# A change to a kernel

A Trainium2 kernel in raw Bass. Each change is traced through the code before it is run; then its result is given, and at the end why.

## The inputs

From the reference program:

~~~python
D_MODEL = 1024
BATCH = 1
SEQ = 256
DEPTH = 1
D_MIX = D_MODEL
HEAD_DIM = 64
RET_WIDTH = D_MIX // 2
SB_WIDTH = D_MIX - RET_WIDTH
N_RET_HEADS = RET_WIDTH // HEAD_DIM
N_SB_HEADS = SB_WIDTH // HEAD_DIM
RET_CHUNK = 128
SB_BLOCK = 128
ROPE_BASE = 10000.0
IN_COLS = 4 * RET_WIDTH + 3 * SB_WIDTH
N_KEYS = 128
N_EXPERTS = N_KEYS * N_KEYS
PEER_HEADS = 8
PEER_TOPK = 16
PEER_QDIM = 256
PEER_HALF = PEER_QDIM // 2
PEER_BLOCK = 128
EPS = 1e-6
N_ATTN_HEADS = 8
N_KV_GROUPS = 2
HEADS_PER_GROUP = N_ATTN_HEADS // N_KV_GROUPS
ATTN_WIDTH = N_ATTN_HEADS * HEAD_DIM
CONV_WIDTH = D_MODEL - ATTN_WIDTH
KV_WIDTH = N_KV_GROUPS * HEAD_DIM
N_BRANCH = 3
CMP_BLOCK = 32
CMP_STRIDE = 16
CMP_HIDDEN = 4 * HEAD_DIM
SEL_BLOCK = 64
SEL_TOPK = 16
WINDOW = 512
Q_BLOCK = 128
CONV_K = 3
D_FF = 4 * D_MODEL
IN_WIDTH = ATTN_WIDTH + 6 * KV_WIDTH + N_BRANCH * N_ATTN_HEADS + 3 * CONV_WIDTH
NEG = -1e30
FORCE_BONUS = 1e4
_drawn_inputs = setup_inputs
def setup_inputs(seed=0):
    out = dict(first_inputs(seed))
    for name, value in second_inputs(seed + 1).items():
        if name != "x":
            out[name + "_2"] = value
    return out
def setup_inputs(seed=0):
    import zlib
    import numpy as np
    out = dict(_drawn_inputs(seed))
    spreads = {}
    factors = {'g_mix_norm_2': 3.368,
     'g_q_2': 8.0,
     'g_k_2': 8.0,
     'b_cmp1_2': 8.0,
     'b_cmp2_2': 38.911,
     'g_out_2': 4.856,
     'g_ffn_norm_2': 4.425}
    for name, (base, spread) in spreads.items():
        noise = np.random.default_rng([zlib.crc32(name.encode()), seed]).standard_normal(out[name].shape)
        drawn = base * np.exp(spread * noise) if base else spread * noise
        out[name] = __import__('jax').numpy.asarray(drawn.astype(out[name].dtype))
    for name, factor in factors.items():
        out[name] = (out[name] * factor).astype(out[name].dtype)
    return out
~~~

## The kernel

This version passes the check below. Parts that the changes do not touch are left out, as marked.

~~~python
import itertools
from contextlib import ExitStack
import numpy as np
import concourse.bass as bass
from concourse import mybir
ALU = mybir.AluOpType
ACT = mybir.ActivationFunctionType
AX = mybir.AxisListType
F32 = mybir.dt.float32
F32R = mybir.dt.float32r
U32 = mybir.dt.uint32
I32 = mybir.dt.int32
P = 128
NB = 2
T = NB * P
D = 1024
KC = D // P
HD = 64
NH = 8
HW = NH * HD
CHUNK = 512
SLOT = KC * CHUNK
PARTS = 4
PART = SLOT // PARTS
RING = 2
# ... lines 26 to 28 left out
NKEY = 128
# ... lines 30 to 40 left out
NCMP = 15
CMPW = 32
CSTEP = 16
NPAIR = CMPW // 2
CF = 256
NG = 2
R = NH // NG
ZW = 2840
DFF = 4096
Z_Q, Z_KC, Z_VC, Z_KS, Z_VS, Z_KW, Z_VW, Z_G, Z_H, Z_C, Z_B = (
    0, 512, 640, 768, 896, 1024, 1152, 1280, 1304, 1816, 2328)
PAIRS = [(0, 0), (0, 1), (1, 1)]
# ... lines 53 to 58 left out
CONST = {}
def constants():
    i = np.arange(P)
    parts = {
# ... lines 63 to 67 left out
    dist = np.empty((P, NB, T))
# ... lines 69 to 79 left out
    parts["freq"] = np.tile(np.float32(10000.0) ** (-np.arange(half, dtype=np.float32) / np.float32(half)), (P, 1))
    parts["iota"] = np.tile(np.arange(NKEY), (P, 1))
    at, out = 0, []
# ... lines 83 to 105 left out
M_SHIFT, M_SCALE, M_SHIFT2, M_SCALE2 = 0, KC, 3 * KC, 4 * KC
G_1, G_2, G_MIX, G_OUT, G_FFN = range(5)
STREAM = (
# ... lines 109 to 133 stand in the diff
    def __call__(self, ins):
        self.n += 1
# ... lines 136 to 140 left out
def two_blocks(nc, a, out, stop=None):
    ctx = ExitStack()
    with ctx:
        def sb(name, shape, dt=F32):
            return ctx.enter_context(nc.sbuf_tensor(name, shape, dt))
        def sem(name):
            return ctx.enter_context(nc.semaphore(name))
# ... lines 148 to 150 left out
        h_tok = sb("h_tok", [P, NB, D])
# ... lines 152 to 168 left out
        st = sb("st", [P, 10, 16])
        cbias = sb("cbias", [P, 2, 2])
        w2 = sb("w2", [P, 2, 2, HD])
        b2 = sb("b2", [1, 2, HD])
        besti = sb("besti", [P, NB, 2, PH, PK], U32)
        gatec = sb("gatec", [P, NB, NH, 3])
        mx = sb("mx", [P, 2, NB, R])
        sm = sb("sm", [P, 2, NB, R])
        kcn = sb("kcn", [64, 2, HD])
        kcq = sb("kcq", [64, HD])
        kcst = sb("kcst", [64, 4])
        kcmpT = sb("kcmpT", [P, 64])
# ... lines 181 to 186 left out
        ps = ctx.enter_context(nc.psum_tensor("ps", [P, 8, 512], F32))
        psf = ps[:, :, :].rearrange("p b n -> p (b n)")
# ... lines 189 to 192 left out
        ident, ones = con("ident"), con("ones")
# ... lines 194 to 236 left out
        qT2 = arena[:, o:o + 1024].rearrange("p (c t) -> p c t", c=4)
        kT2 = arena[:, o + 1024:o + 2048].rearrange("p (r g t) -> p r g t", r=2, g=NG)
        kvA = arena[:, o + 2048:o + 3072].rearrange("p (v g t) -> p v g t", v=2, g=NG)
        blkT = arena[:, o + 3072:o + 4032].rearrange("p (v m c) -> p v m c", v=2, m=NPAIR)
        hdnT = arena[:, o + 4032:o + 4160].rearrange("p (f c) -> p f c", f=2)
        o += 4288
        ptile = arena[:, o:o + 3072].rearrange("p (k n) -> p k n", k=2)
        pT = arena[:, o + 3072:o + 4608].rearrange("p (k r t) -> p k r t", k=3, r=R)
        kdup = arena[:, o:o + 1024].rearrange("p (b r g u d) -> p b r g u d", b=NB, r=2, g=NG, u=2)
        o += 4608
        tmp = arena[:, o:o + 1024].rearrange("p (b n) -> p b n", b=NB)
        hdn_raw = arena[0:2 * NCMP, o:o + 2 * CF]
# ... lines 249 to 253 left out
        sh1 = h_tok[:, :, HW:D]
        sh2 = GATE2.rearrange("p (b n) -> p b n", b=NB)
        convw = late[:, 0:3 * HW].rearrange("p (k n) -> p k n", k=3)
        vbd = spare[:, 0:512].rearrange("p (g r d) -> p g r d", g=NG, r=R)
        pcmp = spare[:, 512:1024].rearrange("p (b h n) -> p b h n", b=NB, h=NH)
        pcT = spare[:, 1024:1536].rearrange("p (b g t) -> p b g t", b=NB, g=NG)
# ... lines 260 to 268 left out
        w_used = sem("w_used")
# ... lines 270 to 272 left out
        emptied_by = {"act": sem("emptied_by_act"), "dve": sem("emptied_by_dve")}
# ... lines 274 to 281 left out
        S = {n: sem(n) for n in names}
# ... lines 283 to 285 left out
        acts_landed = [sem(f"acts_landed{k}") for k in range(AHEAD)]
        block = ctx.enter_context(nc.Block())
# ... lines 288 to 294 stand in the diff
            first = j < ADA_FIRST
            if first:
# ... lines 297 to 305 left out
        def stands(eng, kind, j):
            n = NTH[kind, j]
            if kind in RAW:
                eng.wait_ge(w_used, RAW_BEFORE[n + 1])
            else:
                eng.wait_ge(parts_used, SPLIT_BEFORE[n + 1])
        def slot_left(eng, n):
            if STREAM[n][0] in RAW:
                eng.wait_ge(w_used, RAW_BEFORE[n + 1])
            else:
                eng.wait_ge(split_lo, SPLIT_BEFORE[n + 1])
        def part_of(kind, raw, u, cols=CHUNK):
            if kind in ("wq", "up"):
                return raw.rearrange("p (k n) -> p k n", n=CHUNK)[:, :, u * P:(u + 1) * P]
            part = raw[:, u * PART:(u + 1) * PART]
            return part.rearrange("p (k n) -> p k n", n=CHUNK)[:, :, 0:cols]
        def split_part(kind, v, u, cols=CHUNK):
# ... lines 323 to 330 stand in the diff
            return lambda k: gains[:, which, k:k + 1]
        def width(kind, j):
            return min(CHUNK, ZW - j * CHUNK) if kind == "win2" else CHUNK
        @block.sync
        def _(sp):
# ... lines 336 to 341 left out
            def weights(n):
                kind, j, _ = STREAM[n]
                slot = wring[:, n % RING, :]
# ... lines 345 to 358 left out
                else:
                    w = a[{"win": "w_in", "wout": "w_out", "wq": "w_query", "win2": "w_in2",
                           "wo": "w_o", "up": "w_up"}[kind]]
                    last = min((j + 1) * CHUNK, w.shape[1])
# ... lines 363 to 397 left out
            for u in range(2):
                sp.wait_ge(gates_stored[u], 16 * (T // 32))
# ... lines 400 to 405 left out
            for j in range(2, STEPS):
                weights(NTH["ex", j])
                if j + 2 >= AHEAD and j + 2 < STEPS:
                    sp.wait_ge(S["a_lo_ready"], (j + 3 - AHEAD) * PARTS)
# ... lines 410 to 417 left out
            sp.dma_start(late[:, 0:3 * HW], a["conv_w"].partition_broadcast(P)).then_inc(ld_late, 16)
# ... lines 419 to 425 left out
        def _(pe):
            def slot(n, inner):
# ... lines 428 to 438 stand in the diff
                    at = bank * 512 + GROUPS * j + g
                    mm = pe.matmul(psf[:, at:at + 1], sum_place[j][:, g * P:(g + 1) * P], ones[:, 0:1],
# ... lines 441 to 455 left out
            def split_landed(n, u):
                pe.wait_ge(split_lo, SPLIT_BEFORE[n] + u + 1)
            def token_part(kind, u, bank, cols):
                hi, lo = (split_part(kind, v, u, cols) for v in (w_hi, w_lo))
                for kk in range(2):
                    k = 2 * u + kk
                    for b in range(NB):
                        t = slice(b * P, (b + 1) * P)
                        o = ps[:, bank + b, 0:cols]
                        pe.matmul(o, hT_hi[:, k, t], hi[:, kk, :], start=(k == 0), stop=False)
                        pe.matmul(o, hT_hi[:, k, t], lo[:, kk, :], start=False, stop=False)
                        mm = pe.matmul(o, hT_lo[:, k, t], hi[:, kk, :], start=False, stop=(k == KC - 1))
                mm.then_inc(parts_used, 1)
            def column_part(bank, u):
                hi, lo = (v[:, u, :].rearrange("p (k n) -> p k n", n=P) for v in (w_hi, w_lo))
# ... lines 471 to 476 left out
            def row_part(u, first, last):
                hi, lo = (v[:, u, :].rearrange("p (s n) -> p s n", n=512) for v in (w_hi, w_lo))
# ... lines 479 to 486 left out
            def by_tokens(kind, j, rounds=None, parts=range(PARTS)):
                n = NTH[kind, j]
                bank = free_banks(n)
                for u in parts:
                    if rounds and u % 2 == 0:
# ... lines 492 to 497 stand in the diff
                for u in range(PARTS):
                    split_landed(n, u)
                    column_part(bank, u)
# ... lines 501 to 506 left out
            def turn_h(count, src, scale=lambda b, k: b):
                for b in range(NB):
                    pe.wait_ge(S["h_ready"], count - 1 + b)
# ... lines 510 to 518 left out
            def copied(r):
                pe.wait_ge(S["tr_copied_act"], r)
                pe.wait_ge(S["tr_copied_dve"], r)
            def head_scores(bank, b4):
                for n, (jb, ib) in enumerate(PAIRS):
                    for c in range(4):
                        lo = HD * b4
# ... lines 526 to 528 left out
            def head_values(bank, tile, v, b4):
                for hh in range(4):
                    col = (2 * hh + b4) * HD
# ... lines 532 to 645 left out
            for j in range(TURN_AFTER + 1, STEPS):
                n = NTH["dn", j]
                bank = free_banks(n)
# ... lines 649 to 654 left out
            pe.wait_ge(S["spread_out"], T // TT)
            for j in range(STEPS):
                for u in range(PARTS):
                    pe.wait_ge(S["a_lo_ready"], j * PARTS + u + 1)
# ... lines 659 to 666 stand in the diff
                    for b in range(NB):
                        at = 4 * 512 + (v * NG + g) * T + b * P
# ... lines 669 to 771 stand in the diff
                by_tokens("wo", j, 5 if j == 0 else None)
            turn_x(10)
            for half in range(2):
                h_stands(6, half)
            last = DFF // CHUNK - 1
            for j in range(last + 2):
                if j <= last:
                    by_columns("up", j)
                if j >= 1:
                    for u in range(PARTS):
                        pe.wait_ge(S["a_lo_ready"], (STEPS + j - 1) * PARTS + u + 1)
# ... lines 783 to 785 left out
        def _(act):
            own = Chain(act, act_own)
            def squares(b0, width, view, row):
                for b in range(NB):
                    act.activation(view(b)[1], view(b)[0], ACT.Square,
                                   accum_out=st[:, row, b0 + b:b0 + b + 1]).then_inc(S["sumsq"], 1)
            def add_squares(j, wait, count, junk):
                act.wait_ge(S[wait], count)
                cols = slice(j * CHUNK, (j + 1) * CHUNK)
                for b in range(NB):
                    act.activation(junk[:, b, 0:CHUNK], x_tok[:, b, cols], ACT.Square,
                                   accum_out=st[:, 0, NB * j + b:NB * j + b + 1]).then_inc(S["sumsq"], 1)
            def root(cols, src, dst, wait, count, done):
                act.wait_ge(S[wait], count)
# ... lines 800 to 803 left out
            def split(kind, j, acts=None, last=None, parts=range(PARTS)):
                n = NTH[kind, j]
                act.wait_ge(w_in_slot[n % RING], 16 * (n // RING + 1))
                for u in parts:
                    if acts is not None:
                        if last is not None:
                            act.wait_ge(parts_used, SPLIT_BEFORE[last] + u + 1)
                        act.copy(a_hi[:, u, :], acts[:, u, :]).then_inc(S["a_hi_ready"], 1)
                    if SPLIT_BEFORE[n]:
                        act.wait_ge(parts_used, SPLIT_BEFORE[n] + u + 1 - PARTS)
                    act.copy(split_part(kind, w_hi, u, width(kind, j)),
                             part_of(kind, wring[:, n % RING, :], u, width(kind, j))).then_inc(split_hi, 1)
# ... lines 816 to 918 left out
            def take_spread(turn):
# ... lines 920 to 925 left out
                act.copy(spread[u][:, :, e * TT:(e + 1) * TT],
                         psf[:, at:at + TT * NKEY].rearrange("p (t n) -> p n t", n=NKEY)).then_inc(S["spread_out"], 1)
# ... lines 928 to 931 left out
            for j in range(STEPS):
# ... lines 933 to 950 left out
                if j + 1 == TURN_AFTER - 2:
                    act.wait_ge(S["score_max"], NB)
                    act.activation(sel[:, :, 2, :], sel[:, :, 2, :], ACT.Exp).then_inc(S["exp_done"], 1)
# ... lines 954 to 958 left out
            for b in range(NB):
                act.wait_ge(S["x2_ready"], b + 1)
                act.activation(ptile[:, b, 0:D], x_tok[:, b, :], ACT.Square, accum_out=st[:, 0, b:b + 1])\
                    .then_inc(S["sumsq"], 1)
            root(NB, 1, 2, "var", 3, "std")
            h_round(4, gain=gain(G_MIX))
# ... lines 965 to 995 stand in the diff
                        src = src.unsqueeze(2).to_broadcast([P, NG, R, NCMP])
# ... lines 997 to 1039 stand in the diff
            h_round(5, gain=gain(G_OUT))
            split("wo", 1)
            for j in range(2):
# ... lines 1043 to 1047 left out
            for j in range(DFF // CHUNK + 1):
# ... lines 1049 to 1053 left out
                if j < DFF // CHUNK:
                    b0 = pair("up", j)
                    if j >= 2:
                        act.wait_ge(S["a_lo_ready"], (STEPS + j - 1) * PARTS)
# ... lines 1058 to 1060 left out
        def _(pool):
# ... lines 1062 to 1072 left out
            pool.wait_ge(emptied_by["act"], emptied_count("win", R_K))
            for b in range(NB):
# ... lines 1075 to 1082 left out
                pool.tensor_tensor(dst[:, :, 1, :], dst[:, :, 1, :], rot[1], ALU.add).then_inc(S["rot_ready"], 1)
# ... lines 1084 to 1088 left out
            pool.wait_ge(emptied_by["act"], emptied_count("win2", 4))
            u = z[:, :, Z_H:Z_H + HW]
            pool.tensor_tensor(u, z[:, :, Z_C:Z_C + HW], u, ALU.mult).then_inc(S["u_ready"], 1)
            pool.wait_ge(S["u_ready"], 1)
            for k, v in ((1, sh1), (2, sh2)):
                pool.dma_start(v[k:P, :, :], u[0:P - k, :, :]).then_inc(S["u_shifted"], 16)
# ... lines 1095 to 1101 stand in the diff
            own(pool.tensor_tensor(sh1, sh1, tap(1), ALU.mult))
# ... lines 1103 to 1108 stand in the diff
            own = Chain(dve, dve_own)
            def rstd(turn, n, width):
                dve.tensor_scalar(st[:, 1, 0:n], st[:, 0, 0:n], 1.0 / width, EPS, ALU.mult, ALU.add)\
# ... lines 1112 to 1114 left out
            def copy_round(r, dst):
                dve.wait_ge(S["tr_done"], r)
                dve.tensor_copy(dst, psf[:, 6 * 512:8 * 512]).then_inc(S["tr_copied_dve"], 1)
            def split(kind, j, acts=None, step=None, parts=range(PARTS)):
                n = NTH[kind, j]
                for u in parts:
                    if acts is not None:
                        act_rest(acts, u, step)
                    dve.wait_ge(split_hi, SPLIT_BEFORE[n] + u + 1)
                    hi, lo = (split_part(kind, v, u, width(kind, j)) for v in (w_hi, w_lo))
                    dve.tensor_tensor(lo, part_of(kind, wring[:, n % RING, :], u, width(kind, j)), hi, ALU.subtract)\
                        .then_inc(split_lo, 1)
# ... lines 1127 to 1425 left out
            dve.sem_inc(S["late_free"], 1)
            for n in range(next(placed), SPLIT_BEFORE[NTH["ex", 0]]):
                split("dn", STEPS - 1 - (SPLIT_BEFORE[NTH["ex", 0]] - 1 - n) // PARTS, parts=[n % PARTS])
            def weigh(j):
                act_j = acts_in[j % AHEAD].rearrange("p f (g t) -> p f g t", t=16)
                gates = gates_in[:, j // 2 % 2, :, (j % 2) * EF:(j % 2 + 1) * EF, :].rearrange("p g f t -> p f g t")
                dve.wait_ge(acts_landed[j % AHEAD], 16 * (j // AHEAD + 1))
                dve.wait_ge(gates_landed[j // 2 % 2], 16 * (j // 4 + 1))
                dve.tensor_tensor(act_j, act_j, gates, ALU.mult).then_inc(S["weighed"], 1)
            def act_rest(source, u, step):
                dve.wait_ge(S["a_hi_ready"], step * PARTS + (u + 1))
# ... lines 1437 to 1445 left out
            for b in range(NB):
                own(dve.tensor_tensor(h_tok[:, b, :], psf[:, 1024 * (2 + b):1024 * (3 + b)], GATE2, ALU.mult))
                dve.tensor_tensor(x_tok[:, b, :], x_tok[:, b, :], h_tok[:, b, :], ALU.add).then_inc(S["x2_ready"], 1)
            scales(3, NB, D, 8)
# ... lines 1450 to 1456 stand in the diff
            head_sums(4, zq, sqq)
            def key_sums(r):
# ... lines 1459 to 1472 stand in the diff
                for hi in range(2):
                    win = kvA[:, v, :, :].rearrange("p g (n m two) -> p two m g n", two=2, m=8)
                    code = peT[:, v, 8 * hi:8 * hi + 8].unsqueeze(2).unsqueeze(2).to_broadcast([P, 8, NG, NCMP])
# ... lines 1476 to 1486 stand in the diff
            dve.tensor_tensor(zq, zq, head_gain(3), ALU.mult)
            for r in range(2):
                spread_r = st[:, 9, 4 * r:4 * r + 4].rearrange("p (b g) -> p b g", b=NB)
                own(dve.tensor_tensor(zk[r], zk[r], spread_r.unsqueeze(3).to_broadcast([P, NB, NG, HD]), ALU.mult))
                for b in range(NB):
                    ins = dve.tensor_tensor(kdup[:, b, r, :, :, :],
                                            zk[r][:, b, :, :].unsqueeze(2).to_broadcast([P, NG, 2, HD]),
                                            small[:, 5 + r, :].unsqueeze(1).unsqueeze(1).to_broadcast([P, NG, 2, HD]),
# ... lines 1495 to 1518 stand in the diff
                    return dve.tensor_tensor(dst, src, c, ALU.mult)
                t = tmp[:, :, 0:coef.shape[2] * HD].rearrange("p b (h d) -> p b h d", d=HD)
                own(dve.tensor_tensor(t, src, c, ALU.mult))
                return dve.tensor_tensor(dst, dst, t, ALU.add)
            oh = heads(h_tok[:, :, 0:HW])
# ... lines 1524 to 1540 stand in the diff
                dve.wait_ge(S["kstd"], 1)
                own(dve.reciprocal(kcst[:, 3:4], kcst[:, 2:3]))
                own(dve.scalar_tensor_tensor(kcn[:, 0, :], kcn[:, 0, :], kcst[:, 3:4], small[0:64, 4, :],
                                             ALU.mult, ALU.mult))
                dve.tensor_copy(kcn[:, 1, :], kcn[:, 0, :]).then_inc(S["kcn_ready"], 1)
            def by_head(v):
                return v.rearrange("p (b h) n -> p b h n", b=NB)
            def compressed_scores():
                dve.wait_ge(S["cs_done"], 1)
# ... lines 1550 to 1556 stand in the diff
                own(dve.tensor_reduce(cst[:, 0, :], pcs, AX.X, ALU.max))
                dve.tensor_tensor(pcs, pcs, cst[:, 0, :].unsqueeze(2).to_broadcast([P, NB * NH, CSTEP]),
                                  ALU.subtract).then_inc(S["c_max"], 1)
            def compressed_weights():
                lo, hi = CONST["cmask"]
                mask = const[:, lo:hi].rearrange("p (b n) -> p b n", b=NB)
                dve.wait_ge(S["c_exp"], 1)
                dst = pcmp[:, :, :, 0:CSTEP]
                dve.tensor_tensor(dst, by_head(pcs), mask.unsqueeze(2).to_broadcast([P, NB, NH, CSTEP]), ALU.mult)\
                    .then_inc(S["c_ready"], 1)
                dve.wait_ge(S["c_ready"], 1)
                total, coef = (cst[:, k, :].rearrange("p (b h) -> p b h", b=NB) for k in (1, 2))
                own(dve.tensor_reduce(total, dst, AX.X, ALU.add))
                own(dve.tensor_scalar(total, total, 1e-30, None, ALU.max))
# ... lines 1571 to 1591 stand in the diff
            split("wo", 1)
            for j in range(2):
# ... lines 1594 to 1598 left out
                dve.sem_inc(emptied_by["dve"], 1)
                dve.sem_inc(S["x1_ready"], 1)
# ... lines 1601 to 1603 left out
            for j in range(DFF // CHUNK + 1):
# ... lines 1605 to 1608 left out
                if j < DFF // CHUNK:
                    t = uT[:, j % 2, :, :].rearrange("p f t -> p (f t)")
                    dve.wait_ge(emptied_by["act"], emptied_count("up", j))
# ... lines 1612 to 1665 left out
~~~

## The check

Each version is built for the chip and then run in the instruction-level simulator with its race detector on. The run must end, and the outputs must be finite and agree with the reference within bounds. A version can fail by a data race, a semaphore race, a deadlock, NaN or inf, wrong values, a read of memory that it has not written, or a refusal by the build. The simulator fills memory that was never written with NaN and refuses most reads of bytes that still belong to an earlier tile. The race detector takes semaphore waits and drains, with what follows from them, as order. Queue order serves between TensorE's matmuls and transposes, except in the row-tile case below; on another engine it does not order a compute instruction's write after an earlier compute instruction's read, whatever the distance. It also counts as data races, when nothing orders them, two engines on one PSUM bank and 32-partition quadrant, reads included; two matmuls from different row tiles of one tiling mode into one bank and quadrant; and two Pool instructions in which different Q7 cores both read or both write the same 16 partitions, the cores being counted from each operand's start partition. A wait on an engine's compute instruction covers its earlier compute instructions. Most reads of SBUF or PSUM bytes last written under another tensor's name are refused, padding included.

## Change 1, to the kernel above

~~~diff
--- before.py
+++ after.py
@@ -109,25 +109,31 @@
     [("win", j, "act") for j in WIN] + [("wout", j, "dve") for j in range(2)]
     + [("wq", j, "act") for j in range(4)] + [("dn", j, "act") for j in range(STEPS)]
     + [("ex", j, None) for j in range(STEPS)]
-    + [("win2", j, "act") for j in range(6)] + [("cmp", j, None) for j in range(2)]
+    + [("win2", j, "act") for j in range(3)] + [("cmp", j, None) for j in range(2)]
+    + [("win2", j, "act") for j in range(3, 6)]
     + [("wo", j, "dve") for j in range(2)]
     + [("up", 0, "act")]
     + [x for j in range(1, 8) for x in (("up", j, "act"), ("down", j - 1, None))] + [("down", 7, None)]
 )
 NTH = {(k, j): n for n, (k, j, _) in enumerate(STREAM)}
 def emptied():
-    found, count, place = {}, {"act": 0, "dve": 0}, 0
-    for n, (_, _, who) in enumerate(STREAM):
+    found, count, last = {}, {"act": 0, "dve": 0}, {0: None, 1: None}
+    pair = 0
+    for n, (kind, j, who) in enumerate(STREAM):
         if who:
             count[who] += 1
-            found[n] = (place, who, count[who])
-            place += 1
+            if kind != "win2" or j < 3:
+                pair = 1 - pair if found else 0
+            elif j == 3:
+                pair = PAIR_BESIDE
+            found[n] = (pair, who, count[who], last[pair])
+            last[pair] = (who, count[who])
     return found
+PAIR_BESIDE = 1
 RAW = ("cmp",)
 SPLIT_BEFORE = [sum(k not in RAW for k, _, _ in STREAM[:n]) * PARTS for n in range(len(STREAM) + 1)]
 RAW_BEFORE = [sum(k in RAW for k, _, _ in STREAM[:n]) for n in range(len(STREAM) + 1)]
 EMPTIED = emptied()
-BY_PLACE = {p: (who, c) for p, who, c in EMPTIED.values()}
 class Chain:
     def __init__(self, eng, sem):
         self.eng, self.sem, self.n = eng, sem, 0
@@ -288,7 +294,7 @@
         def emptied_count(kind, j):
             return EMPTIED[NTH[kind, j]][2]
         def pair(kind, j):
-            return 2 * (EMPTIED[NTH[kind, j]][0] % 2)
+            return 2 * EMPTIED[NTH[kind, j]][0]
         def ada_rows(j):
             return a["ada_w"][:, j * CHUNK:(j + 1) * CHUNK].rearrange("(k p) n -> p k n", p=P)
         def ada_landed(eng, j):
@@ -323,8 +329,6 @@
             if kind in ("wq", "up"):
                 return v[:, u, :].rearrange("p (k n) -> p k n", n=P)
             return v[:, u, :].rearrange("p (k n) -> p k n", n=CHUNK)[:, :, 0:cols]
-        def bank_set(i):
-            return 4 - 4 * (i % 2)
         def column(v, first):
             return lambda k: v[:, first + k:first + k + 1]
         def gain(which):
@@ -428,11 +432,10 @@
                 pe.wait_ge(w_in_slot[n % RING], 16 * (n // RING + 1))
                 return wring[:, n % RING, :].rearrange("p (k n) -> p k n", n=inner)
             def free_banks(n):
-                place = EMPTIED[n][0]
-                if place >= 2:
-                    who, count = BY_PLACE[place - 2]
-                    pe.wait_ge(emptied_by[who], count)
-                return 2 * (place % 2)
+                pair_of, _, _, before = EMPTIED[n]
+                if before:
+                    pe.wait_ge(emptied_by[before[0]], before[1])
+                return 2 * pair_of
             def ada_columns(j, bank):
                 pe.wait_ge(S["ada_summed"], summed(j))
                 for g in range(GROUPS):
@@ -492,6 +495,11 @@
                         h_stands(rounds, u // 2)
                     split_landed(n, u)
                     token_part(kind, u, bank, width(kind, j))
+            def token_parts(kind, j, parts):
+                n = NTH[kind, j]
+                for u in parts:
+                    split_landed(n, u)
+                    token_part(kind, u, pair(kind, j), width(kind, j))
             def by_columns(kind, j):
                 n = NTH[kind, j]
                 bank = free_banks(n)
@@ -659,8 +667,10 @@
                     split_landed(NTH["ex", j], u)
                     row_part(u, j == 0 and u == 0, j == STEPS - 1 and u == PARTS - 1)
             turn_x(6)
-            for j in range(3):
+            for j in range(2):
                 by_tokens("win2", j, 4 if j == 0 else None)
+            free_banks(NTH["win2", 2])
+            token_parts("win2", 2, range(0, 2))
             pe.wait_ge(S["kv_ready"], 1)
             for v in range(2):
                 for g in range(NG):
@@ -669,103 +679,134 @@
                         mm = pe.transpose(psf[:, at:at + P],
                                           kvdup[:, b, v, g, :, :].rearrange("p u d -> p (u d)"), ident)
             mm.then_inc(S["c_tr"], 1)
-            for j in (3, 4, 5):
-                by_tokens("win2", j)
+            token_parts("win2", 2, range(2, PARTS))
+            pe.wait_ge(S["blk_ready"], 1)
+            for v in range(2):
+                w = slot(NTH["cmp", v], CF)
+                for m in range(NPAIR):
+                    mm = pe.matmul(ps[0:2 * NCMP, 0, v * CF:(v + 1) * CF], blkT[:, v, m, :], w[:, m, :],
+                                   start=(m == 0), stop=(m == NPAIR - 1))
+                mm.then_inc(w_used, 1)
             pe.wait_ge(S["kv_ready"], 2)
             pe.wait_ge(S["kv_copied"], 1)
             turn_round(lambda k, b: z[:, b, k * P:(k + 1) * P] if k < 4 else
                        kdup[:, b, (k - 4) // 2, (k - 4) % 2, :, :].rearrange("p u d -> p (u d)"), KC)
-            pe.wait_ge(emptied_by["act"], emptied_count("win2", 5))
-            pe.wait_ge(S["blk_ready"], 1)
-            for v in range(2):
-                w = slot(NTH["cmp", v], CF)
-                for m in range(NPAIR):
-                    mm = pe.matmul(ps[0:2 * NCMP, 3, v * CF:(v + 1) * CF], blkT[:, v, m, :], w[:, m, :],
-                                   start=(m == 0), stop=(m == NPAIR - 1))
-                mm.then_inc(w_used, 1)
-            copied(3)
-            def scores(i):
-                br, lo = i // 2, HD * (i % 2)
+            def scores(i, b):
+                br, lo, n = i // 2, HD * (i % 2), (b + 1) * P
+                if i:
+                    pe.wait_ge(S["pt_out"], 2 * (i - 1) + b + 1)
                 for r in range(R):
-                    for b in range(NB):
-                        at = bank_set(i) * 512 + (r * P if b == 0 else 512 + r * T)
-                        mm = pe.matmul(psf[:, at:at + (b + 1) * P], qT2[lo:lo + HD, r, b * P:(b + 1) * P],
-                                       kT2[lo:lo + HD, br, r // 2, 0:(b + 1) * P], start=True, stop=True)
+                    at = (4 + b) * 512 + r * n
+                    mm = pe.matmul(psf[:, at:at + n], qT2[lo:lo + HD, r, b * P:(b + 1) * P],
+                                   kT2[lo:lo + HD, br, r // 2, 0:n], start=True, stop=True)
                 mm.then_inc(S["s_done"], 1)
-            def weigh(i):
-                br, pt, bank = i // 2, ptile[:, i % 2, :], bank_set(i)
-                pe.wait_ge(S["p_ready"], i + 1)
+            def turn_weights(i, b):
+                pt = ptile[:, i % 2, :]
+                pe.wait_ge(S["p_ready"], 2 * i + b + 1)
                 for n, (jb, ib) in enumerate(PAIRS):
-                    for r in range(R):
-                        lo = r * P if ib == 0 else 512 + r * T + jb * P
-                        at = (bank + n) * 512 + r * P
-                        mm = pe.transpose(psf[:, at:at + P], pt[:, lo:lo + P], ident)
+                    if ib == b:
+                        for r in range(R):
+                            lo = r * P if b == 0 else 512 + r * T + jb * P
+                            at = (4 + n) * 512 + r * P
+                            mm = pe.transpose(psf[:, at:at + P], pt[:, lo:lo + P], ident)
                 mm.then_inc(S["pt_done"], 1)
-                pe.wait_ge(S["pt_out"], i + 1)
-                if i >= 2:
-                    pe.wait_ge(S["o_out"], i - 1)
-                elif i == 0:
-                    pe.wait_ge(S["c_max"], 1)
+            def values(i, b):
+                pe.wait_ge(S["pt_out"], 2 * i + b + 1)
+                if i and b == 0:
+                    pe.wait_ge(S["o_out"], i)
                 for r in range(R):
-                    col = (Z_VS, Z_VW)[br] + (r // 2) * HD
-                    v = [z[:, b, col:col + HD] for b in range(NB)]
-                    o = ps[:, bank + 3, :]
-                    pe.matmul(o[:, r * HD:(r + 1) * HD], pT[:, 0, r, :], v[0], start=True, stop=True)
-                    at = (R + r) * HD
-                    pe.matmul(o[:, at:at + HD], pT[:, 1, r, :], v[0], start=True, stop=False)
-                    mm = pe.matmul(o[:, at:at + HD], pT[:, 2, r, :], v[1], start=False, stop=True)
+                    col = (Z_VS, Z_VW)[i // 2] + (r // 2) * HD
+                    v = [z[:, k, col:col + HD] for k in range(NB)]
+                    o = psf[:, 7 * 512 + (b * R + r) * HD:7 * 512 + (b * R + r + 1) * HD]
+                    if b == 0:
+                        mm = pe.matmul(o, pT[:, 0, r, :], v[0], start=True, stop=True)
+                    else:
+                        pe.matmul(o, pT[:, 1, r, :], v[0], start=True, stop=False)
+                        mm = pe.matmul(o, pT[:, 2, r, :], v[1], start=False, stop=True)
                 mm.then_inc(S["o_done"], 1)
-            scores(0)
+            def win2_parts(j, parts):
+                if 0 in parts:
+                    free_banks(NTH["win2", j])
+                token_parts("win2", j, parts)
+            win2_parts(3, [0])
             pe.wait_ge(S["hdn_raw_out"], 1)
             for c in range(4):
-                at = 7 * 512 + 320 + c * 32
+                at = 512 + 320 + c * 32
                 mm = pe.transpose(psf[:, at:at + 2 * NCMP], hdn_raw[:, c * P:(c + 1) * P], ident[0:2 * NCMP, 0:2 * NCMP])
             mm.then_inc(S["hdn_turned"], 1)
-            scores(1)
+            win2_parts(3, [1])
+            copied(3)
+            scores(0, 0)
+            scores(0, 1)
+            win2_parts(3, [2])
             pe.wait_ge(S["hdn_out"], 1)
             pe.wait_ge(ld_cmp, 64)
             for f in range(2):
-                pe.matmul(ps[0:64, 7, 0:HD], hdnT[:, f, :], w2[:, 0, f, :], start=(f == 0), stop=False)
-            pe.matmul(ps[0:64, 7, 0:HD], ones[0:1, 0:64], b2[:, 0, :], start=False, stop=True)
+                pe.matmul(ps[0:64, 1, 0:HD], hdnT[:, f, :], w2[:, 0, f, :], start=(f == 0), stop=False)
+            pe.matmul(ps[0:64, 1, 0:HD], ones[0:1, 0:64], b2[:, 0, :], start=False, stop=True)
             for g in range(NG):
-                o = ps[:, 7, (2 + g) * HD:(3 + g) * HD]
+                o = ps[:, 1, (2 + g) * HD:(3 + g) * HD]
                 for f in range(2):
                     pe.matmul(o, hdnV[:, f, g, :, :].rearrange("p r n -> p (r n)"), w2[:, 1, f, :],
                               start=(f == 0), stop=False)
                 mm = pe.matmul(o, ones[0:1, :], b2[:, 1, :], start=False, stop=True)
             mm.then_inc(S["kcmp"], 1)
+            win2_parts(3, [3])
+            turn_weights(0, 0)
+            turn_weights(0, 1)
+            win2_parts(4, [0])
+            values(0, 0)
+            values(0, 1)
+            scores(1, 0)
+            scores(1, 1)
+            win2_parts(4, [1])
             pe.wait_ge(S["kcn_ready"], 1)
             pe.wait_ge(S["vcmp_out"], 1)
-            pe.transpose(ps[:, 7, 256:320], kcn[:, :, :].rearrange("p u d -> p (u d)"), ident[0:64, 0:64])\
+            pe.transpose(ps[:, 1, 256:320], kcn[:, :, :].rearrange("p u d -> p (u d)"), ident[0:64, 0:64])\
                 .then_inc(S["c_tr"], 1)
+            win2_parts(4, [2])
+            turn_weights(1, 0)
             pe.wait_ge(S["kct_copied"], 1)
             for b in range(NB):
                 for h in range(NH):
                     lo, g = HD * (h % 2), h // R
-                    at = (3 + 4 * (h % 2)) * 512 + (b * R + h // 2) * CSTEP
+                    at = (h % 2) * 512 + (b * R + h // 2) * CSTEP
                     mm = pe.matmul(psf[:, at:at + CSTEP], qT2[lo:lo + HD, h // 2, b * P:(b + 1) * P],
                                    kcmpT[lo:lo + HD, g * 32:g * 32 + CSTEP], start=True, stop=True)
             mm.then_inc(S["cs_done"], 1)
-            weigh(0)
-            scores(2)
-            weigh(1)
-            scores(3)
-            weigh(2)
+            win2_parts(4, [3])
+            turn_weights(1, 1)
+            values(1, 0)
+            scores(2, 0)
+            win2_parts(5, [0])
+            values(1, 1)
+            scores(2, 1)
+            win2_parts(5, [1, 2])
+            turn_weights(2, 0)
+            win2_parts(5, [3])
             pe.wait_ge(S["c_ready"], 1)
             for b in range(NB):
                 for g in range(NG):
-                    at = 4 * 512 + (b * NG + g) * P
+                    at = (b * NG + g) * P
                     mm = pe.transpose(psf[:, at:at + P],
                                       pcmp[:, b, g * R:(g + 1) * R, :].rearrange("p r n -> p (r n)"), ident)
             mm.then_inc(S["c_tr"], 1)
-            weigh(3)
+            turn_weights(2, 1)
+            values(2, 0)
+            scores(3, 0)
+            values(2, 1)
+            scores(3, 1)
             pe.wait_ge(S["c_out"], 1)
             for b in range(NB):
                 for g in range(NG):
-                    at = (5 + b) * 512 + g * 256
+                    at = b * 512 + g * 256
                     mm = pe.matmul(psf[:, at:at + 256], pcT[:, b, g, :],
                                    vbd[:, g, :, :].rearrange("p r d -> p (r d)"), start=True, stop=True)
             mm.then_inc(S["co_done"], 1)
+            turn_weights(3, 0)
+            turn_weights(3, 1)
+            values(3, 0)
+            values(3, 1)
             turn_h(8, lambda b, k: h_tok[:, b, k * P:(k + 1) * P] if k < 4 else z[:, b, Z_H + (k - 4) * P:Z_H + (k - 3) * P],
                    lambda b, k: b if k < 4 else 2 + b)
             for j in range(2):
@@ -965,31 +1006,29 @@
             def take_win2(j):
                 b0, n = pair("win2", j), width("win2", j)
                 empty("win2", j, z[:, :, j * CHUNK:j * CHUNK + n], ps[:, b0:b0 + 2, 0:n])
-            for j in range(3):
+            for j in range(2):
                 split("win2", j + 1)
                 take_win2(j)
+            split("win2", 3, parts=range(0, 2))
             act.wait_ge(S["c_tr"], 1)
             kv = psf[:, 4 * 512:6 * 512].rearrange("p (v g t) -> p v g t", v=2, g=NG)
             act.copy(kvA[0:64, :, :, :], kv[0:64, :, :, :])
             act.copy(kvA[64:P, :, :, 0:T - 1], kv[64:P, :, :, 1:T]).then_inc(S["kv_copied"], 1)
-            split("win2", 4)
-            take_win2(3)
+            split("win2", 3, parts=range(2, PARTS))
+            take_win2(2)
             root(32, 4, 6, "zrms", 1, "zstd")
             act.wait_ge(emptied_by["act"], emptied_count("win2", 2))
             act.activation(gatec[:, :, :, :].rearrange("p b h k -> p b (h k)"), z[:, :, Z_G:Z_H], ACT.Sigmoid)\
                 .then_inc(S["ret_gate"], 1)
-            split("win2", 5)
-            take_win2(4)
-            take_win2(5)
+            stands(act, "cmp", 1)
+            act.copy(hdn_raw, ps[0:2 * NCMP, 0, :]).then_inc(S["hdn_raw_out"], 1)
             copy_round(3, qT2.rearrange("p c t -> p (c t)"))
+            split("win2", 4, parts=[0])
             act.wait_ge(ld_cmp, 64)
-            act.wait_ge(S["blk_ready"], 1)
-            stands(act, "cmp", 1)
-            act.copy(hdn_raw, ps[0:2 * NCMP, 3, :]).then_inc(S["hdn_raw_out"], 1)
             act.wait_ge(S["hdn_turned"], 1)
             for v in range(2):
                 for f in range(2):
-                    at = 7 * 512 + 320 + (2 * v + f) * 32
+                    at = 512 + 320 + (2 * v + f) * 32
                     src = psf[:, at:at + 2 * NCMP].rearrange("p (g n) -> p g n", g=NG)
                     dst = hdnT[:, f, :].rearrange("p (g n) -> p g n", g=NG)[:, :, 0:NCMP]
                     if v == 1:
@@ -997,43 +1036,64 @@
                         dst = hdnV[:, f, :, :, 0:NCMP]
                     ins = act.activation(dst, src, ACT.Gelu_apprx_tanh, bias=cbias[:, v, f:f + 1])
             ins.then_inc(S["hdn_out"], 1)
+            def exp_batch(i, b):
+                act.wait_ge(S["s_max"], 2 * i + b + 1)
+                n = (b + 1) * P
+                for r in range(R):
+                    t = ptile[:, i % 2, b * 512 + r * n:b * 512 + (r + 1) * n]
+                    ins = act.activation(t, t, ACT.Exp, bias=mx[:, i % 2, b, r:r + 1],
+                                         accum_out=sm[:, i % 2, b, r:r + 1])
+                ins.then_inc(S["p_ready"], 1)
+            def take_turned(i, b):
+                act.wait_ge(S["pt_done"], 2 * i + b + 1)
+                if i:
+                    act.wait_ge(S["o_done"], 2 * (i - 1) + b + 1)
+                act.copy(pT[:, b:2 * b + 1].rearrange("p k r t -> p (k r t)"),
+                         psf[:, (4 + b) * 512:(5 + 2 * b) * 512]).then_inc(S["pt_out"], 1)
+            split("win2", 4, parts=[1])
+            exp_batch(0, 0)
+            split("win2", 4, parts=[2])
+            exp_batch(0, 1)
+            take_win2(3)
+            take_turned(0, 0)
+            take_turned(0, 1)
             act.wait_ge(S["kvar"], 1)
             act.activation(kcst[:, 2:3], kcst[:, 1:2], ACT.Sqrt).then_inc(S["kstd"], 1)
             for g in range(NG):
                 for r in range(R):
-                    ins = act.copy(vbd[32 * r:32 * r + 32, g, r, :], ps[32 * r:32 * r + 32, 7, (2 + g) * HD:(3 + g) * HD])
+                    ins = act.copy(vbd[32 * r:32 * r + 32, g, r, :], ps[32 * r:32 * r + 32, 1, (2 + g) * HD:(3 + g) * HD])
             ins.then_inc(S["vcmp_out"], 1)
-            def exp_batch(i):
-                act.wait_ge(S["s_max"], i + 1)
-                for b in range(NB):
-                    for r in range(R):
-                        lo, n = (r * P, P) if b == 0 else (512 + r * T, T)
-                        t = ptile[:, i % 2, lo:lo + n]
-                        ins = act.activation(t, t, ACT.Exp, bias=mx[:, i % 2, b, r:r + 1],
-                                             accum_out=sm[:, i % 2, b, r:r + 1])
-                ins.then_inc(S["p_ready"], 1)
-            def take_turned(i):
-                act.wait_ge(S["pt_done"], i + 1)
-                if i >= 1:
-                    act.wait_ge(S["o_done"], i)
-                base = bank_set(i) * 512
-                act.copy(pT.rearrange("p k r t -> p (k r t)"), psf[:, base:base + 3 * 512]).then_inc(S["pt_out"], 1)
-            exp_batch(0)
+            split("win2", 4, parts=[3])
+            split("win2", 5, parts=[0])
+            exp_batch(1, 0)
+            split("win2", 5, parts=[1])
+            exp_batch(1, 1)
             act.wait_ge(S["c_tr"], 2)
-            act.copy(kcmpT[:, :], ps[:, 7, 256:320]).then_inc(S["kct_copied"], 1)
+            act.copy(kcmpT[:, :], ps[:, 1, 256:320]).then_inc(S["kct_copied"], 1)
+            split("win2", 5, parts=[2])
+            take_turned(1, 0)
+            take_win2(4)
+            take_turned(1, 1)
             act.wait_ge(S["c_max"], 1)
             act.activation(pcs, pcs, ACT.Exp).then_inc(S["c_exp"], 1)
-            take_turned(0)
-            for i in range(1, 4):
-                exp_batch(i)
-                take_turned(i)
+            split("win2", 5, parts=[3])
+            exp_batch(2, 0)
+            exp_batch(2, 1)
+            take_turned(2, 0)
+            take_win2(5)
+            take_turned(2, 1)
             act.wait_ge(S["c_tr"], 3)
-            act.copy(pcT.rearrange("p b g t -> p (b g t)"), ps[:, 4, :]).then_inc(S["c_out"], 1)
+            act.copy(pcT.rearrange("p b g t -> p (b g t)"), ps[:, 0, :]).then_inc(S["c_out"], 1)
+            exp_batch(3, 0)
+            exp_batch(3, 1)
+            for b in range(NB):
+                take_turned(3, b)
             act.wait_ge(S["conv_out"], 1)
+            for b in range(NB):
+                act.activation(sh1[:, b, :], z[:, b, Z_H:Z_H + HW], ACT.Square, accum_out=st[:, 0, 2 + b:3 + b])
             act.wait_ge(S["o_out"], 5)
             for b in range(NB):
-                act.activation(tmp[:, b, :], h_tok[:, b, 0:HW], ACT.Square, accum_out=st[:, 0, b:b + 1])
-                act.activation(sh1[:, b, :], z[:, b, Z_H:Z_H + HW], ACT.Square, accum_out=st[:, 0, 2 + b:3 + b])\
+                act.activation(tmp[:, b, :], h_tok[:, b, 0:HW], ACT.Square, accum_out=st[:, 0, b:b + 1])\
                     .then_inc(S["sumsq"], 1)
             root(4, 1, 2, "var", 4, "std")
             split("wo", 0)
@@ -1095,7 +1155,6 @@
                 pool.dma_start(v[0:k, 1, :], u[P - k:P, 0, :]).then_inc(S["u_shifted"], 16)
             pool.wait_ge(ld_late, 16)
             pool.wait_ge(S["u_shifted"], 64)
-            pool.wait_ge(emptied_by["act"], emptied_count("win2", 5))
             def tap(k):
                 return convw[:, k, :].unsqueeze(1).to_broadcast([P, NB, HW])
             own(pool.tensor_tensor(u, u, tap(2), ALU.mult))
@@ -1103,6 +1162,7 @@
             own(pool.tensor_tensor(sh2, sh2, tap(0), ALU.mult))
             own(pool.tensor_tensor(sh1, sh1, sh2, ALU.add))
             own(pool.tensor_tensor(u, u, sh1, ALU.add))
+            pool.wait_ge(emptied_by["act"], emptied_count("win2", 5))
             pool.tensor_tensor(u, u, z[:, :, Z_B:Z_B + HW], ALU.mult).then_inc(S["conv_out"], 1)
         @block.vector
         def _(dve):
@@ -1450,7 +1510,6 @@
             split("win2", 0, parts=range(PARTS - 1, PARTS))
             h_round(4, gain=gain(G_MIX))
             split("win2", 1)
-            split("win2", 2)
             zq = heads(z[:, :, Z_Q:Z_Q + HW])
             zk = [heads(z[:, :, c:c + NG * HD]) for c in (Z_KS, Z_KW)]
             dve.wait_ge(emptied_by["act"], emptied_count("win2", 0))
@@ -1459,14 +1518,16 @@
                 tk = tmp_k
                 own(dve.tensor_tensor(tk, zk[r], zk[r], ALU.mult))
                 return dve.tensor_reduce(st[:, 5, 4 * r:4 * r + 4].rearrange("p (b g) -> p b g", b=NB), tk, AX.X, ALU.add)
+            split("win2", 2, parts=[0])
             dve.wait_ge(emptied_by["act"], emptied_count("win2", 1))
             for v, c in enumerate((Z_KC, Z_VC)):
                 for b in range(NB):
                     src = z[:, b, c:c + NG * HD].rearrange("p (g d) -> p g d", g=NG)
                     ins = dve.tensor_copy(kvdup[:, b, v, :, :, :], src.unsqueeze(2).to_broadcast([P, NG, 2, HD]))
             ins.then_inc(S["kv_ready"], 1)
+            split("win2", 2, parts=range(1, PARTS))
             own(key_sums(0))
-            split("win2", 3)
+            split("win2", 3, parts=range(0, 2))
             dve.wait_ge(S["kv_copied"], 1)
             dve.wait_ge(ld_cmp, 64)
             for v in range(2):
@@ -1476,11 +1537,10 @@
                     dst = blkT[:, v, 8 * hi:8 * hi + 8, :].rearrange("p m (g n) -> p m g n", g=NG)
                     ins = dve.tensor_tensor(dst, win[:, 0, :, :, hi:hi + NCMP], code, ALU.add)
             ins.then_inc(S["blk_ready"], 1)
-            split("win2", 4)
+            split("win2", 3, parts=range(2, PARTS))
             dve.wait_ge(emptied_by["act"], emptied_count("win2", 2))
             own(key_sums(1))
             dve.tensor_scalar(st[:, 4:6, :], st[:, 4:6, :], 1.0 / HD, EPS, ALU.mult, ALU.add).then_inc(S["zrms"], 1)
-            split("win2", 5)
             dve.wait_ge(S["zstd"], 1)
             own(dve.reciprocal(st[:, 8:10, :], st[:, 6:8, :]))
             own(dve.tensor_tensor(zq, zq, over_heads(8), ALU.mult))
@@ -1495,24 +1555,22 @@
                                             ALU.mult)
             ins.then_inc(S["kv_ready"], 1)
             copy_round(3, kT2.rearrange("p r g t -> p (r g t)"))
-            def bias_batch(i):
-                pt, base = ptile[:, i % 2, :], bank_set(i) * 512
-                dve.wait_ge(S["s_done"], i + 1)
+            def bias_batch(i, b):
+                n = (b + 1) * P
+                pt = ptile[:, i % 2, b * 512:b * 512 + R * n]
+                dve.wait_ge(S["s_done"], 2 * i + b + 1)
                 if i >= 2:
-                    dve.wait_ge(S["pt_done"], i - 1)
+                    dve.wait_ge(S["pt_done"], 2 * (i - 2) + b + 1)
                 lo, hi = CONST["dist"]
                 dist = const[:, lo:hi].rearrange("p (b s) -> p b s", b=NB)
-                for b in range(NB):
-                    for r in range(R):
-                        at, n = (r * P, P) if b == 0 else (512 + r * T, T)
-                        slope = 2.0 ** -(2 * r + i % 2 + 1)
-                        ins = dve.scalar_tensor_tensor(pt[:, at:at + n], dist[:, b, 0:n], slope,
-                                                       psf[:, base + at:base + at + n], ALU.mult, ALU.add)
+                for r in range(R):
+                    slope = 2.0 ** -(2 * r + i % 2 + 1)
+                    at = (4 + b) * 512 + r * n
+                    ins = dve.scalar_tensor_tensor(pt[:, r * n:(r + 1) * n], dist[:, b, 0:n], slope,
+                                                   psf[:, at:at + n], ALU.mult, ALU.add)
                 own(ins)
-                dve.tensor_reduce(mx[:, i % 2, 0, :], pt[:, 0:512].rearrange("p (r s) -> p r s", r=R), AX.X, ALU.max,
-                                  negate=True)
-                dve.tensor_reduce(mx[:, i % 2, 1, :], pt[:, 512:1536].rearrange("p (r s) -> p r s", r=R), AX.X,
-                                  ALU.max, negate=True).then_inc(S["s_max"], 1)
+                dve.tensor_reduce(mx[:, i % 2, b, :], pt.rearrange("p (r s) -> p r s", r=R), AX.X, ALU.max,
+                                  negate=True).then_inc(S["s_max"], 1)
             def add_branch(coef, src, dst, fresh):
                 c = coef.unsqueeze(3).to_broadcast([P, NB, coef.shape[2], HD])
                 if fresh:
@@ -1524,17 +1582,17 @@
             def take_out(i):
                 br, par = i // 2, i % 2
                 s = sm[:, i % 2, :, :]
-                dve.wait_ge(S["p_ready"], i + 1)
+                dve.wait_ge(S["p_ready"], 2 * i + 2)
                 own(dve.tensor_scalar(s, s, 1e-30, None, ALU.max))
                 own(dve.reciprocal(s, s))
                 own(dve.tensor_tensor(s, s, gatec[:, :, par::2, br + 1], ALU.mult))
-                dve.wait_ge(S["o_done"], i + 1)
-                own(add_branch(s, ps[:, bank_set(i) + 3, :].rearrange("p (b r d) -> p b r d", b=NB, r=R),
+                dve.wait_ge(S["o_done"], 2 * i + 2)
+                own(add_branch(s, ps[:, 7, :].rearrange("p (b r d) -> p b r d", b=NB, r=R),
                                oh[:, :, par::2, :], br == 0))
                 dve.sem_inc(S["o_out"], 1)
             def compressed_norm():
                 dve.wait_ge(S["kcmp"], 1)
-                own(dve.tensor_copy(kcn[:, 0, :], ps[0:64, 7, 0:HD]))
+                own(dve.tensor_copy(kcn[:, 0, :], ps[0:64, 1, 0:HD]))
                 own(dve.tensor_tensor(kcq[:, :], kcn[:, 0, :], kcn[:, 0, :], ALU.mult))
                 own(dve.tensor_reduce(kcst[:, 0:1], kcq[:, :], AX.X, ALU.add))
                 dve.tensor_scalar(kcst[:, 1:2], kcst[:, 0:1], 1.0 / HD, EPS, ALU.mult, ALU.add).then_inc(S["kvar"], 1)
@@ -1550,7 +1608,7 @@
                 lo, hi = CONST["cdist"]
                 dist = const[:, lo:hi].rearrange("p (b n) -> p b n", b=NB)
                 for h in range(NH):
-                    raw = ps[:, 3 + 4 * (h % 2), 0:NB * R * CSTEP].rearrange("p (b h n) -> p b h n", b=NB, n=CSTEP)
+                    raw = ps[:, h % 2, 0:NB * R * CSTEP].rearrange("p (b h n) -> p b h n", b=NB, n=CSTEP)
                     ins = dve.scalar_tensor_tensor(by_head(pcs)[:, :, h, :], dist, 2.0 ** -(h + 1),
                                                    raw[:, :, h // 2, :], ALU.mult, ALU.add)
                 own(ins)
@@ -1571,21 +1629,33 @@
                 own(dve.reciprocal(total, total))
                 own(dve.tensor_tensor(coef, total, gatec[:, :, :, 0], ALU.mult))
                 return coef
-            bias_batch(0)
+            split("win2", 4, parts=[0])
+            bias_batch(0, 0)
+            split("win2", 4, parts=[1])
+            bias_batch(0, 1)
+            split("win2", 4, parts=[2])
             compressed_norm()
-            bias_batch(1)
-            compressed_scores()
-            coef = compressed_weights()
+            split("win2", 4, parts=[3])
+            split("win2", 5, parts=[0])
+            bias_batch(1, 0)
+            bias_batch(1, 1)
+            split("win2", 5, parts=[1])
             dve.wait_ge(S["ret_gate"], 2)
             take_out(0)
-            bias_batch(2)
+            split("win2", 5, parts=[2])
+            compressed_scores()
+            split("win2", 5, parts=[3])
+            bias_batch(2, 0)
+            coef = compressed_weights()
             take_out(1)
-            bias_batch(3)
+            bias_batch(2, 1)
+            bias_batch(3, 0)
             take_out(2)
+            bias_batch(3, 1)
+            dve.wait_ge(S["co_done"], 1)
+            own(add_branch(coef, psf[:, 0:2 * 512].rearrange("p (b h d) -> p b h d", b=NB, d=HD), oh, False))
+            dve.sem_inc(S["o_out"], 1)
             take_out(3)
-            dve.wait_ge(S["co_done"], 1)
-            own(add_branch(coef, psf[:, 5 * 512:7 * 512].rearrange("p (b h d) -> p b h d", b=NB, d=HD), oh, False))
-            dve.sem_inc(S["o_out"], 1)
             scales(4, 2 * NB, HW, 10)
             split("wo", 0)
             h_round(5, gain=gain(G_OUT))
~~~

### Trace

1. Hunks in order.
- STREAM: `cmp` 0 and 1 move between `win2` 2 and 3. `emptied()` now stores a pair and the pair's previous emptier; `win2` 3 to 5 stay on `PAIR_BESIDE = 1` (banks 2, 3).
- `pair`, `free_banks`: follow the new tuple. `bank_set` goes and `token_parts` is added.
- PE: `win2` 2 is split around the kv transposes. `cmp` goes to bank 0 right after it. Scores, turns and values go per `(i, b)` on banks 4, 5-6 and 7. Compressed work moves to banks 0 and 1. `win2` 3 to 5 are interleaved.
- ACT: `win2` 3 parts 0, 1 are split before the `c_tr` wait, and parts 2, 3 after the kv copies. `exp_batch` and `take_turned` go per `(i, b)`, and the squares are reordered.
- Pool: the `emptied_count("win2", 5)` wait moves to just before the `Z_B` product.
- DVE: splits are spread out, `bias_batch` goes per `(i, b)`, and PSUM reads follow the new banks.

2. Pair numbers. `found` toggles the pair from 0. Before `win2` 0 come `len(WIN)` `win`, 2 `wout`, 4 `wq` and STEPS `dn` entries. `WIN` and `STEPS` are not printed; 3584 input columns over 512 suggest 7, and an even STEPS would put `win2` 0, 1, 2 on pairs 1, 0, 1. Then `cmp` in bank 0 follows `win2` 1. DVE's `dve.wait_ge(emptied_by["act"], emptied_count("win2", 1))` precedes `kv_ready`, which PE awaits. Bank 0 is free on that reading.

3. Per-`(i, b)` chain on banks 4 to 6. `scores(i, b)` waits `pt_out >= 2*(i-1)+b+1`. For (1,0) that is 1, ACT's read of bank 4 for batch (0,0); for (3,1) it is 6, the copy of (2,1). `turn_weights(i, b)` waits `p_ready >= 2*i+b+1`, which ACT raises after `s_max`, itself after `own(ins)` closed the DVE read of the scores. Widths: b=0 gives 4·128 = 512 (bank 4), b=1 gives 4·256 = 1024 (banks 5, 6). Row tiles 0 and 64 alternate in bank 4 between i=0 and i=1, but `pt_out` separates them, so queue order is not relied on.

4. Bank 7 and `pT`. `values(i, 0)` waits `o_out >= i`: 1, 2, 3 for i = 1, 2, 3, given by `take_out(0..2)`. `take_out(i)` waits `o_done >= 2*i+2`. `take_turned(i, b)` waits `o_done >= 2*(i-1)+b+1` before overwriting its part of `pT`. Counts meet at 8.

5. Compressed banks 0, 1. Could ACT and DVE both read bank 1 at once? DVE copies `ps[0:64, 1, 0:HD]` under `own` before raising `kvar`; ACT's `vbd` copies stand behind `act.wait_ge(S["kvar"], 1)`. The `kcn` transpose waits `vcmp_out`, the compressed scores wait `kct_copied`, and the pcmp transposes wait `c_ready`. Ordered throughout.

6. `hdn_raw` shares bytes with `tmp`. ACT's copy comes before PE's `hdn_turned` transposes, and DVE first writes `tmp` in `take_out(2)`, behind its `o_done` wait. The dropped `blk_ready` wait is implied by `stands(act, "cmp", 1)`, since PE waits `blk_ready` before either increment of `w_used`.

7. Weight ring, where the stream order matters. `RING = 2` and the slot is `n % RING`. Call `win2` 0 entry n0. Then `win2` 1 = n0+1, `win2` 2 = n0+2, `cmp` 0 = n0+3, `cmp` 1 = n0+4, `win2` 3 = n0+5. So `win2` 3 takes the slot of `cmp` 0. Who needs `win2` 3 landed, and when?

8. ACT order after the change: `split("win2", 1)`, `take_win2(0)`, `split("win2", 2)`, `take_win2(1)`, then `split("win2", 3, parts=range(0, 2))`. That begins `act.wait_ge(w_in_slot[n % RING], 16 * (n // RING + 1))` with n = n0+5. The count requires every earlier load of this slot, `cmp` 0 included, plus the load of `win2` 3. Only after it does ACT reach `act.wait_ge(S["c_tr"], 1)`, the two kv copies and `.then_inc(S["kv_copied"], 1)`.

9. When can the load of `win2` 3 start? The slot holds `cmp` 0 until PE has read it; `slot_left` states the rule for such an entry: `eng.wait_ge(w_used, RAW_BEFORE[n + 1])`, here 1. The call inside `weights` is among the left-out lines, but an earlier load would overwrite `cmp` 0 before its matmuls. `w_used` 1 comes from the first `mm.then_inc(w_used, 1)` of PE's `cmp` loop.

10. PE's `cmp` loop stands behind `pe.wait_ge(S["blk_ready"], 1)`. DVE raises `blk_ready` after `dve.wait_ge(S["kv_copied"], 1)`, because `blkT` is computed from `kvA`. `kv_copied` is raised only by ACT, past the split of step 8. The cycle is: ACT split of `win2` 3 → SP load into `cmp` 0's slot → `w_used` 1 → PE `cmp` 0 → `blk_ready` → DVE → `kv_copied` → ACT.

11. Could something break the cycle? `parts_used` is no help: PE has finished parts 0, 1 of `win2` 2, so that wait is met, but it comes after the `w_in_slot` wait. DVE also sits in `split("win2", 3, parts=range(0, 2))`, waiting `split_hi`, before its `kv_copied` wait, so it stops on the same ACT split. The old order had `cmp` after `win2` 5, so no split ACT needed for `kv_copied` was loaded over an unread `cmp` slot. ACT runs its stream in program order, and the Trainium skill's hang page counts an unsatisfiable set of semaphore waits as a usual cause of a hang.

12. Remaining places. Pool's moved wait still precedes the only read of `Z_B`. The earlier tap products use `Z_H`, which is column 1304 to 1816, in `win2` pieces 2 and 3; piece 3 also writes 1536 to 2047, overlapping `u`. Pool first waits `emptied_count("win2", 4)` before forming `u`, so both halves have landed.

13. Forecast: the cycle of steps 8 to 10 needs no particular timing; it closes on every schedule in which SP respects the `cmp` 0 slot. The single reservation is the unseen wait in `weights`; without it the load would race with PE's read of `cmp` 0. The printed `slot_left` points to the wait. The run should stop with ACT, DVE, PE and SP waiting on each other.

Verdict before the run: it deadlocks (chance of passing: 5 in 100).

### Result

The version deadlocked.

~~~text
DeadlockException: Deadlock detected!
simulate(): machine quiescent with 8 timeline(s) still parked — deadlock:
  Core 0: DVE waits for ACT, ACT waits for SP, SP waits for PE, PE waits for DVE.
  Core 0: DVE is stuck at I-13553 (TensorTensor, kernel.py:1185): split_hi (Sem118) is 320 and must be >= 321. ACT I-10490 (TensorCopy, kernel.py:855) would add 1, but comes 1 instruction after I-10489, where ACT is stuck; 83 more instructions would add to it.
  Core 0: ACT is stuck at I-10489 (EventSemaphore, just before kernel.py:855): w_in_slot0 (Sem115) is 656 and must be >= 672. SP I-366 (DMACopy, kernel.py:369) would add 16, but SP is stuck at it; 10 more instructions would add to it.
  Core 0: SP is stuck at I-366 (DMACopy, kernel.py:369): w_used (Sem117) is 0 and must be >= 1. PE I-7208 (Matmult, kernel.py:687) would add 1, but comes 16 instructions after I-7192, where PE is stuck; 1 more instruction would add to it.
  Core 0: PE is stuck at I-7192 (EventSemaphore, just before kernel.py:687): blk_ready (Sem183) is 0 and must be >= 1. DVE I-13561 (TensorTensor, kernel.py:1538) would add 1, but comes 6 instructions after I-13553, where DVE is stuck.
  Core 0: PL is stuck at I-10961 (TensorTensor, kernel.py:1151): emptied_by_act (Sem121) is 45 and must be >= 48. ACT I-10502 (Activation, kernel.py:878) would add 1, but comes 8 instructions after I-10489, where ACT is stuck; 11 more instructions would add to it.
~~~

## Trying a fix

Steps 8 to 11 found this cycle: `w_in_slot0` 656 of 672, `w_used` 0, `blk_ready` 0, with DVE at `split_hi` 320 of 321. ACT must raise `kv_copied`, and DVE `blk_ready`, before either splits `win2` 3; moving one engine alone leaves a cycle.

~~~diff
--- before.py
+++ after.py
@@ -1010,10 +1010,9 @@
                 split("win2", j + 1)
                 take_win2(j)
-            split("win2", 3, parts=range(0, 2))
             act.wait_ge(S["c_tr"], 1)
             kv = psf[:, 4 * 512:6 * 512].rearrange("p (v g t) -> p v g t", v=2, g=NG)
             act.copy(kvA[0:64, :, :, :], kv[0:64, :, :, :])
             act.copy(kvA[64:P, :, :, 0:T - 1], kv[64:P, :, :, 1:T]).then_inc(S["kv_copied"], 1)
-            split("win2", 3, parts=range(2, PARTS))
+            split("win2", 3)
             take_win2(2)
             root(32, 4, 6, "zrms", 1, "zstd")
@@ -1528,5 +1527,4 @@
             split("win2", 2, parts=range(1, PARTS))
             own(key_sums(0))
-            split("win2", 3, parts=range(0, 2))
             dve.wait_ge(S["kv_copied"], 1)
             dve.wait_ge(ld_cmp, 64)
@@ -1538,5 +1536,5 @@
                     ins = dve.tensor_tensor(dst, win[:, 0, :, :, hi:hi + NCMP], code, ALU.add)
             ins.then_inc(S["blk_ready"], 1)
-            split("win2", 3, parts=range(2, PARTS))
+            split("win2", 3)
             dve.wait_ge(emptied_by["act"], emptied_count("win2", 2))
             own(key_sums(1))
~~~

`blk_ready` then needs only `win2` 0 to 2, so PE can free the `cmp` 0 slot and SP can load `win2` 3. Part numbers and counts stay the same, and the later interleaving traces through without a cycle. The risks are the unprinted position of the `ld_cmp` loads in SP's queue and bytes shared by unprinted views, which the deadlock may have hidden. Passing is likely. Chance of passing: 80 in 100.

The patched version passed the check.

The pass confirms that this cycle is gone, with the new stream, banks and interleaving kept; the patched version was not run on a chip. It cures the fault and adds no wait. It gives up splitting `win2` 3 parts 0 and 1 before the kv copies. "needs only `win2` 0 to 2" omits `dve.wait_ge(ld_cmp, 64)`; "must" binds only in this stream order. Streaming `win2` 3 before `cmp` 0 is another place to mend.

## Why change 1 failed

The rule comes from the code: a raw slot is reloaded only after `w_used`, so no work that leads to that read may stand behind a wait for the new load. The original streamed `cmp` after `win2` 5; `win2` 3 then followed `win2` 1 in its slot and waited only for that entry's split. A chip would hang too (not run).

The trace in hindsight. The forecast was right. Steps 7 to 10 decided it, with step 11 adding that DVE stops in its own split of `win2` 3; that, not the `kv_copied` wait, is where the message finds DVE. Three steps rested on left-out lines. Step 2 guessed seven `win` entries and an even STEPS: `emptied_by_act` 48 for `win2` 4, and slot 0's count of 672, which makes `win2` 3 entry 82, give 7 and 32. So 45 emptied entries precede `win2` 0, and pairs 1, 0, 1 hold. Steps 9 and 13 left open SP's wait for `cmp` 0's slot: SP stands at `w_used` 0 of 1. Pool's stop at 45 of 48 is a consequence of ACT's stop.

To carry over. When entries of a weight stream are reordered over a ring of slots, list for each moved or displaced entry which entry held its slot before, and check that no engine awaits the new load ahead of work that the old entry's reader needs.
